# A change to a kernel

A Trainium2 kernel in Tile. Each change is traced through the code before it is run; then its result is given, and at the end why.

## The inputs

From the reference program:

~~~python
D_MODEL = 1024
BATCH = 1
SEQ = 1024
DEPTH = 2
N_MIXERS = 2
N_ATTN_LAYERS = (DEPTH + 1) // 2
N_HGRN_LAYERS = DEPTH // 2
ATT_HEADS = 16
ATT_HEAD_DIM = 64
ATT_KV_HEADS = 2
Q_LORA_RANK = 256
IDX_HEADS = 8
IDX_DIM = 128
INDEX_TOPK = 256
Q_BLOCK = 128
ATT_KV_DIM = ATT_KV_HEADS * ATT_HEAD_DIM
ATT_IN_DIM = Q_LORA_RANK + 2 * ATT_KV_DIM + IDX_DIM + IDX_HEADS
HGRN_EXPAND = 128
HGRN_HEADS = D_MODEL // HGRN_EXPAND
HGRN_F_DIM = HGRN_HEADS * HGRN_EXPAND
HGRN_V_DIM = D_MODEL // HGRN_HEADS
HGRN_CHUNK = 64
HGRN_IN_DIM = 2 * HGRN_F_DIM + D_MODEL + D_MODEL
D_FF = -(-8 * D_MODEL // (3 * 256)) * 256
ROPE_THETA = 500000.0
ATT_ROT_DIM = ATT_HEAD_DIM // 4
IDX_ROT_DIM = IDX_DIM // 4
DEEPNORM_ALPHA = (2 * DEPTH) ** 0.25
DEEPNORM_BETA = (8 * DEPTH) ** -0.25
LN_EPS = 1e-5
RMS_EPS = 1e-6
kernel_name = "dsa_hgrn2_interleaved_deepnorm"
~~~

The reference program's inputs, by name, type and shape:

~~~text
x: float32 [1, 1024, 1024]
positions: int32 [1, 1024]
att_w_in: float32 [1, 1024, 648]
att_g_cq: float32 [1, 256]
att_w_uq: float32 [1, 256, 1024]
att_w_iq: float32 [1, 256, 1024]
att_g_ik: float32 [1, 128]
att_b_ik: float32 [1, 128]
att_w_o: float32 [1, 1024, 1024]
hgrn_lb_logits: float32 [2, 1024]
hgrn_w_in: float32 [1, 1024, 4096]
hgrn_g_norm: float32 [1, 128]
hgrn_w_o: float32 [1, 1024, 1024]
ffn_w_gate: float32 [2, 1024, 2816]
ffn_w_up: float32 [2, 1024, 2816]
ffn_w_down: float32 [2, 2816, 1024]
ln_g: float32 [2, 2, 1024]
ln_b: float32 [2, 2, 1024]
~~~

## The kernel

This version passes the check below. Parts that the changes do not touch are left out, as marked.

~~~python
import math
from contextlib import ExitStack, contextmanager
import numpy as np
import concourse.bass as bass
from concourse import mybir
F32 = mybir.dt.float32
F32R = mybir.dt.float32r
BF16 = mybir.dt.bfloat16
F16 = mybir.dt.float16
I32 = mybir.dt.int32
U8 = mybir.dt.uint8
U16 = mybir.dt.uint16
AF = mybir.ActivationFunctionType
ALU = mybir.AluOpType
PSUM = bass.MemoryType.PSUM
P = 128
T = 1024
D = 1024
NT = T // P
KD = D // P
DFF = 2816
NFF = DFF // P
ALPHA = 4.0**0.25
LN_EPS = 1e-5
RMS_EPS = 1e-6
# ... lines 26 to 30 left out
    rest = decimal.Decimal("0.159154943091895335768883763372514362034459645740456448747667")
    parts = []
    for _ in range(4):
        e = math.floor(math.log2(float(rest)))
        scale = decimal.Decimal(2) ** (11 - e)
# ... lines 36 to 40 left out
class Core:
# ... lines 42 to 44 left out
        self.small = pools["small"]
        self.big = self.wa = self.gbp = None
        self.ident = ident
        self.resid = None
        self.n = 0
    @contextmanager
    def psum(self):
        tc = self.tc
        with (
            tc.tile_pool(name=self.name("psA"), bufs=4, space=PSUM, reuse_waits="tile") as self.psA,
            tc.tile_pool(name=self.name("psB"), bufs=2, space=PSUM, reuse_waits="tile") as self.psB,
            tc.tile_pool(name=self.name("psC"), bufs=2, space=PSUM, reuse_waits="tile") as self.psC,
        ):
            yield
    def name(self, s):
        self.n += 1
        return f"{s}_{self.n}"
    def tile(self, pool, shape, dt, tag, **kw):
        return pool.tile(shape, dt, tag=tag, name=self.name(tag), **kw)
    def ps_a(self):
        return [self.tile(self.psA, [P, 512], F32, "A") for _ in range(2)]
    def ps_b(self):
# ... lines 67 to 78 stand in the diff
        mm(out, a[0], b[1], start=False, stop=False)
        mm(out, a[1], b[0], start=False, stop=last)
    def rsqrt(self, x, n, scale, eps, tag):
        nc, v = self.nc, self.nc.vector
        h = self.tile(self.small, [P, n], F32, tag + "h")
        y = self.tile(self.small, [P, n], F32, tag + "y")
        t = self.tile(self.small, [P, n], F32, tag + "t")
        v.tensor_scalar(h, x, scale, eps, op0=ALU.mult, op1=ALU.add)
        v.tensor_scalar(y.bitcast(I32), h.bitcast(I32), -0.5, 1597463007.0, op0=ALU.mult, op1=ALU.add)
        for _ in range(3):
            v.tensor_tensor(t, y, y, op=ALU.mult)
            v.scalar_tensor_tensor(t, t, -0.5, h, op0=ALU.mult, op1=ALU.mult)
            v.scalar_tensor_tensor(y, t, 1.5, y, op0=ALU.add, op1=ALU.mult)
        return y
    def layer_norm(self, ts, g, b, engs=None):
# ... lines 94 to 96 left out
        for i, t in enumerate(ts):
            r = self.resid[:, t, :]
            st = self.tile(self.small, [P, 2, 6], F32, "lnst")
            for c in range(2):
                v.bn_stats(st[:, c, :], r[:, c * 512 : (c + 1) * 512])
            v.bn_aggr(mv[:, i, :], st.rearrange("p a b -> p (a b)"))
        rs = self.rsqrt(mv[:, :, 1], n, 1.0, LN_EPS, f"ln{n}")
        mr = self.tile(self.small, [P, n], F32, f"lnmr{n}")
        v.scalar_tensor_tensor(mr, mv[:, :, 0], -1.0, rs, op0=ALU.mult, op1=ALU.mult)
        for i, t in enumerate(ts):
            r = self.resid[:, t, :]
# ... lines 108 to 133 stand in the diff
            for c in range(2):
                ps = self.ps_c() if c or tail is not None else self.ps_b()
                for i, (h, w) in enumerate(parts):
                    ht = tuple(x[:, (off + n) * P : (off + n + 1) * P] for x in h)
                    wt = tuple(x[:, c * 512 : (c + 1) * 512] for x in w)
                    self.mm3(ps, ht, wt, i == 0, i == len(parts) - 1)
                r = self.resid[:, t, c * 512 : (c + 1) * 512]
                if first:
                    v.scalar_tensor_tensor(r, r, ALPHA, ps, op0=ALU.mult, op1=ALU.add)
                else:
                    v.tensor_tensor(r, r, ps, op=ALU.add)
            if tail is not None:
                tail(t)
    def row(self):
        return self.tile(self.gbp, [P, D], F32, "gb", bufs=2)
    def load_gb(self, g, b):
        gb = [self.row() for _ in range(2)]
# ... lines 151 to 355 stand in the diff
        self.nc.sync.dma_start(pt, pos)
        self.nc.sync.dma_start(it, inv.partition_broadcast(P))
        return pt, it
    def rope_tables(self, cp, wp, pt, it):
        nc, v = self.nc, self.nc.vector
        n = NT * 16
        pf = self.tile(wp, [P, NT], F32, "posf")
# ... lines 363 to 398 left out
    def rope(self, eng, pool, tag, x, half, cos, sin):
        nh = x.shape[1]
        shape = [P, nh, 2, half]
        xv = x.rearrange("p n (j h) -> p n j h", j=2)
# ... lines 403 to 405 left out
        eng.tensor_tensor(tmp, xv, bc(sin), op=ALU.mult)
        eng.tensor_tensor(xv, xv, bc(cos), op=ALU.mult)
        eng.tensor_tensor(xv[:, :, 0, :], xv[:, :, 0, :], tmp[:, :, 1, :], op=ALU.subtract)
        eng.tensor_tensor(xv[:, :, 1, :], xv[:, :, 1, :], tmp[:, :, 0, :], op=ALU.add)
    def split(self, hi, lo, x):
        self.nc.scalar.copy(hi, x)
        self.nc.vector.tensor_tensor(lo, x, hi.bitcast(F32), op=ALU.subtract)
    ORDER = (3, 4, 5, 2, 1, 7, 6)
    def raw(self, shape):
# ... lines 415 to 434 stand in the diff
        how = {1: (b11, b22, ALU.add), 2: b11, 3: (b12, b22, ALU.subtract), 4: (b21, b11, ALU.subtract), 5: b22,
               6: (b11, b12, ALU.add), 7: (b21, b22, ALU.add)}
        hi, lo = self.parts(self.xp, [P, 4, 256], n, "x")
        src = how[n]
        eng = gp if n in (4, 2, 7) else v
        if not isinstance(src, tuple):
            nc.scalar.copy(hi, src)
            eng.tensor_tensor(lo, src, hi.bitcast(F32), op=ALU.subtract)
        elif n in (6, 7):
            dst = b12 if n == 6 else b21
            v.tensor_tensor(dst, src[0], src[1], op=src[2])
            nc.scalar.copy(hi, dst)
            eng.tensor_tensor(lo, dst, hi.bitcast(F32), op=ALU.subtract)
        else:
            for i in range(2):
                sl = slice(2 * i, 2 * i + 2)
                x = self.raw([P, 2, 256])
                v.tensor_tensor(x, src[0][:, sl, :], src[1][:, sl, :], op=src[2])
# ... lines 453 to 462 stand in the diff
        how = {1: (a11, a22, ALU.add), 2: (a21, a22, ALU.add), 3: a11, 4: a22, 5: (a11, a12, ALU.add),
               6: (a21, a11, ALU.subtract), 7: (a12, a22, ALU.subtract)}
        hi, lo = self.parts(self.wp, [P, 512], n, "w")
# ... lines 466 to 581 stand in the diff
        with (
            tc.tile_pool(name="kv", bufs=1, side="right") as kvp,
            tc.tile_pool(name="qd", bufs=1, space=bass.MemoryType.DRAM) as qd,
        ):
            s = self.att = type("Att", (), {})()
            s.a = a
# ... lines 588 to 597 left out
            with (
                tc.tile_pool(name="cs", bufs=1) as csp,
                tc.tile_pool(name="at", bufs=1, reuse_waits="tile") as tp,
# ... lines 601 to 604 left out
            rp = ctx.enter_context(tc.tile_pool(name="res", bufs=1, reuse_waits="tile"))
            self.resid = self.tile(rp, [P, NT, D], F32, "resid")
            self.gbp = ctx.enter_context(tc.tile_pool(name="gb", bufs=1, reuse_waits="tile"))
            with (
                tc.tile_pool(name="wo", bufs=1, reuse_waits="tile") as self.big,
                tc.tile_pool(name="bt", bufs=1, reuse_waits="tile") as bp,
                tc.tile_pool(name="psL", bufs=2, space=PSUM, reuse_waits="tile") as s.psL,
                tc.tile_pool(name="psI", bufs=1, space=PSUM, reuse_waits="tile") as s.psI,
                tc.tile_pool(name="psT", bufs=2, space=PSUM, reuse_waits="tile") as s.psT,
                tc.tile_pool(name="psO", bufs=2, space=PSUM, reuse_waits="tile") as s.psO,
                tc.tile_pool(name="psW", bufs=1, space=PSUM, reuse_waits="tile") as s.psW,
# ... lines 616 to 621 left out
        nc, v, gp, s = self.nc, self.nc.vector, self.nc.gpsimd, self.att
        a = s.a
        IN = 648
        xs, xin = {}, {}
# ... lines 626 to 629 left out
        pos, inv = self.rope_load(tp, a["pos"], a["inv"])
        wq, wk = [
            [tuple(self.tile(ap, [P, 1024], F32R, f"{n}{c}{k}") for c in "hl") for k in range(2)]
# ... lines 633 to 636 left out
        slots = [(tp, "qx", 2)] * 2 + [(s.sel, f"sc{i}", 1) for i in (3, 2, 1, 0)]
        def raw(i, n):
            pool, tag, bufs = slots[i % len(slots)]
            return self.tile(pool, [P, n], F32, tag, bufs=bufs)
# ... lines 641 to 644 left out
        gcq = self.tile(ap, [P, 256], F32, "gcq")
        gik = self.tile(ap, [P, P], F32, "gik")
        bik = self.tile(ap, [P, P], F32, "bik")
        for d, n in ((gcq, "gcq"), (gik, "gik"), (bik, "bik")):
            nc.sync.dma_start(d, a[n].partition_broadcast(P))
        def part(h, l, r, eng=gp):
# ... lines 651 to 694 left out
            sq = self.tile(tp, [P, 2], F32, "sq", bufs=2)
# ... lines 696 to 705 left out
            kk = self.tile(tp, [P, 2, 2, 2, 64], F32, "kk")
# ... lines 707 to 798 left out
        S = (j + 1) * P
        return (1, S) if S <= 512 else (2, S // 2)
    def index(self, j):
        nc, v, gp, s = self.nc, self.nc.vector, self.nc.gpsimd, self.att
        bp = s.sel
        nch, n = self.chunks(j)
        S = nch * n
        sc = self.tile(bp, [P, S], F32, f"sc{j % 4}")
        def load(k):
            raw = self.tile(bp, [P, P], F32, "itr", bufs=2)
            nc.sync.dma_start(raw, s.ids[j][:, k, :])
            it = [self.tile(bp, [P, P], F32R, f"it{i}", bufs=3) for i in range(2)]
            nc.scalar.copy(it[0], raw)
            gp.tensor_tensor(it[1], raw, it[0].bitcast(F32), op=ALU.subtract)
            return it
# ... lines 814 to 846 left out
        nc, v, gp, s = self.nc, self.nc.vector, self.nc.gpsimd, self.att
# ... lines 848 to 881 left out
        hi = cand.bitcast(F32)
# ... lines 883 to 922 left out
        self.norms = []
        nc, v, gp, s = self.nc, self.nc.vector, self.nc.gpsimd, self.att
        wo, gb = [], []
        oh, ol = [[self.tile(self.big, [P, 4, T], F32R, f"{n}{i}") for i in range(2)] for n in ("xh", "xl")]
        def load(k):
            nc.sync.dma_start(self.resid[:, k, :], s.a["w_o"][k])
# ... lines 929 to 980 left out
        raw = self.tile(bp, [P, 4, P], F32, "qr", bufs=2)
# ... lines 982 to 992 left out
        S = nch * n
        hh = gi * 8 + h
# ... lines 995 to 1008 left out
        nc.scalar.activation(p, p, AF.Exp, bias=nm, scale=-1.0, accum_out=sm[:, h : h + 1])
        for s0 in range(0, j + 1, 4):
            m = min(4, j + 1 - s0)
            pt = self.tile(s.psT, [P, 512], F32, "T")
# ... lines 1013 to 1026 left out
    def heads_out(self, bp, gi, po, sm, oth, otl):
# ... lines 1028 to 1036 left out
        of = o.rearrange("p h d -> p (h d)")
        pt = self.tile(self.att.psO, [P, 512], F32, "O").rearrange("p (k c) -> p k c", k=4)
# ... lines 1039 to 1041 left out
    def att_out(self, j, o, wo, gb):
        for c in range(2):
            pw = self.tile(self.att.psW, [P, 512], F32, "W")
            for k in range(KD):
                ws = tuple(w[:, c * 512 : (c + 1) * 512] for w in wo[k])
                self.mm3(pw, (o[0][:, k, :], o[1][:, k, :]), ws, k == 0, k == KD - 1)
                if k % 2:
                    yield
            r = self.resid[:, j, c * 512 : (c + 1) * 512]
            self.nc.vector.scalar_tensor_tensor(r, r, ALPHA, pw, op0=ALU.mult, op1=ALU.add)
# ... lines 1052 to 1058 stand in the diff
        tc.tile_pool(name="const", bufs=1) as cp,
        tc.tile_pool(name="small", bufs=2) as small,
        ExitStack() as ctx,
    ):
        idt = cp.tile([P, P], F32, name="ident")
        nc.sync.dma_start(idt, ident)
        c = Core(tc, dict(small=small), idt)
        a = dict(pos=pos, inv=inv, gcq=gcq, gik=gik, bik=bik, w_in=w_in, w_uq=w_uq, w_iq=w_iq, w_o=w_o)
# ... lines 1067 to 1078 stand in the diff
             "0x1.fa8b84p-14", "0x1.be2188p-15", "0x1.88ec22p-16", "0x1.5a0f4ep-17", "0x1.30c94ep-18"]
def _layout(inputs):
    i = {k: np.asarray(v) for k, v in inputs.items()}
    def cols(w, n):
        lead = w.shape[:-2]
        w = w.reshape(*lead, KD, P, -1, n)
        m = len(lead)
# ... lines 1086 to 1096 stand in the diff
        x=i["x"][0],
        ident=np.eye(P, dtype=np.float32),
        lvl=lvl,
        inv=np.array([float.fromhex(f) for f in _INV_FREQ], np.float32),
        pos=i["positions"].reshape(NT, P).T,
        gcq=i["att_g_cq"][0],
        gik=i["att_g_ik"][0],
        bik=i["att_b_ik"][0],
        w_in=i["att_w_in"][0].reshape(KD, P, -1),
        w_uq=i["att_w_uq"][0].reshape(2, P, D),
# ... lines 1107 to 1116 stand in the diff
        lnb=i["ln_b"],
    )
def kernel(**inputs):
    import numpy as _np
    import concourse.bacc as _bacc
    import concourse.tile as _tile
# ... lines 1123 to 1127 left out
    for name in _ARGS:
        a = _np.ascontiguousarray(laid[name])
        arrays[f"in_{name}_dram"] = a
        args.append(nc.dram_tensor(f"in_{name}_dram", a.shape, _mybir.dt.from_np(a.dtype), kind="ExternalInput").ap())
    for i, (shape, dtype) in enumerate(_OUTS):
        dt = _mybir.dt.from_np(_np.dtype(dtype))
        args.append(nc.dram_tensor(f"out_{i}_dram", shape, dt, kind="ExternalOutput").ap())
# ... lines 1135 to 1140 left out
~~~

## The check

Each version is built for the chip and then run in the instruction-level simulator with its race detector on. The run must end, and the outputs must be finite and agree with the reference within bounds. A version can fail by a data race, a semaphore race, a deadlock, NaN or inf, wrong values, a read of memory that it has not written, or a refusal by the build. The simulator fills memory that was never written with NaN and refuses most reads of bytes that still belong to an earlier tile. Tile gives a tile its slot at its first write; tiles of one tag take their slots in the order in which the code first writes them, while other ready work may be reordered; a deadlock over slots is found when the kernel is built.

## Change 1, to the kernel above

~~~diff
--- before.py
+++ after.py
@@ -67,12 +67,6 @@
         return self.tile(self.psB, [P, 512], F32, "B")
     def ps_c(self):
         return self.tile(self.psC, [P, 512], F32, "C")
-    def alloc_xT(self):
-        self.xh, self.xl = zip(
-            *([self.tile(self.big, [P, 4, T], F32R, f"x{c}{i}") for c in "hl"] for i in range(2))
-        )
-    def xt(self, k, lo, hi):
-        return self.xh[k // 4][:, k % 4, lo:hi], self.xl[k // 4][:, k % 4, lo:hi]
     def mm3(self, out, a, b, first, last):
         mm = self.nc.tensor.matmul
         mm(out, a[0], b[0], start=first, stop=False)
@@ -108,26 +102,15 @@
             self.nc.scalar.activation(r, r, AF.Identity, bias=mr[:, i : i + 1], scale=rs[:, i : i + 1])
             (engs[i] if engs else self.nc.gpsimd).tensor_tensor(r, r, g, op=ALU.mult)
             v.tensor_tensor(r, r, b, op=ALU.add)
-    def transpose_x(self, t):
-        for i in range(2):
-            ps = self.ps_b().rearrange("p (k c) -> p k c", k=4)
-            for k in range(4):
-                c = (4 * i + k) * P
-                self.nc.tensor.transpose(ps[:, k, :], self.resid[:, t, c : c + P], self.ident)
-            hi = self.xh[i][:, :, t * P : (t + 1) * P]
-            lo = self.xl[i][:, :, t * P : (t + 1) * P]
-            self.nc.scalar.copy(hi, ps)
-            self.nc.vector.tensor_tensor(lo, ps, hi.bitcast(F32), op=ALU.subtract)
-    def weight(self, pool, src, tag, raw, kt=None, eng=None):
+    def weight(self, parts, src, raw, eng=None):
         nc = self.nc
-        hi = self.tile(pool, [P, 1024], F32R, tag + "h")
-        lo = self.tile(pool, [P, 1024], F32R, tag + "l")
-        nc.sync.dma_start(raw, src)
-        nc.scalar.copy(hi, raw)
-        (eng or nc.gpsimd).tensor_tensor(lo, raw, hi.bitcast(F32), op=ALU.subtract)
-        if kt is None:
-            return hi, lo
-        return tuple(w.rearrange("p (a b) -> p a b", a=kt) for w in (hi, lo))
+        n = D // len(raw)
+        for i, x in enumerate(raw):
+            sl = slice(i * n, (i + 1) * n)
+            nc.sync.dma_start(x, src[:, sl])
+            nc.scalar.copy(parts[0][:, sl], x)
+            (eng or nc.gpsimd).tensor_tensor(parts[1][:, sl], x, parts[0][:, sl].bitcast(F32), op=ALU.subtract)
+        return parts
     def down(self, parts, tiles, first, tail, off=0):
         v = self.nc.vector
         for n, t in enumerate(tiles):
@@ -151,205 +134,6 @@
         for d, src in zip(gb, (g, b)):
             self.nc.sync.dma_start(d, src.partition_broadcast(P))
         return gb
-    def proj(self, out, w, lo, hi):
-        for k in range(KD):
-            self.mm3(out, (w[0][:, k, :], w[1][:, k, :]), self.xt(k, lo, hi), k == 0, k == KD - 1)
-    def hgrn(self, lbl, wqf, wig, wo, gn, lvl, g, b, norms):
-        nc, tc, v = self.nc, self.tc, self.nc.vector
-        HB = 512
-        NB = HB // P
-        with ExitStack() as ctx:
-            def pool(name, bufs=1):
-                return ctx.enter_context(tc.tile_pool(name=name, bufs=bufs, reuse_waits="tile"))
-            self.big, self.wa = pool("xT"), pool("wa", 4)
-            vps, hps, ops = [pool("hgv0")], [pool("hgh0")], [pool("hgo1")]
-            vps.append(pool("hgv1"))
-            hps.append(pool("hgh1"))
-            ops = [pool("hgo0")] + ops + [pool("hgo2")]
-            cp, dp, rp = pool("hgc"), pool("hgd"), pool("hgr")
-            NH = 8
-            self.alloc_xT()
-            for t in range(NT - len(norms)):
-                self.transpose_x(t)
-            lt = self.tile(cp, [P, 2, NH], F32, "lbl")
-            nc.sync.dma_start(lt, lbl)
-            gnt = self.tile(cp, [P, P], F32, "gnorm")
-            nc.sync.dma_start(gnt, gn.partition_broadcast(P))
-            lv = self.tile(cp, [P, 8, P], U8, "lvl")
-            lvi = self.tile(dp, [P, 8, P], I32, "dh")
-            nc.sync.dma_start(lvi, lvl)
-            v.tensor_copy(lv, lvi)
-            m = self.tile(cp, [P, NH], F32, "lbm")
-            v.tensor_tensor(m, lt[:, 0, :], lt[:, 1, :], op=ALU.max)
-            for i in range(2):
-                v.tensor_tensor(lt[:, i, :], lt[:, i, :], m, op=ALU.subtract)
-            nc.scalar.activation(lt, lt, AF.Exp)
-            v.tensor_tensor(m, lt[:, 0, :], lt[:, 1, :], op=ALU.add)
-            v.reciprocal(m, m)
-            for i in range(2):
-                v.tensor_tensor(lt[:, i, :], lt[:, i, :], m, op=ALU.mult)
-            lb = self.tile(cp, [P, NH], F32, "lb")
-            v.tensor_tensor(lb, lt[:, 0, :], lt[:, 1, :], op=ALU.add)
-            v.tensor_tensor(lb, lb, lt[:, 0, :], op=ALU.subtract)
-            oml = self.tile(cp, [P, NH], F32, "oml")
-            v.tensor_scalar(oml, lb, -1.0, 1.0, op0=ALU.mult, op1=ALU.add)
-            gb = None
-            todo = []
-            heads = {}
-            def load(h):
-                raw = self.row
-                if h == 0:
-                    slots = iter([self.tile(vp, [P, D], F32, tag) for vp in vps for tag in ("vt", "gs")])
-                    raw = lambda: next(slots)
-                qf = [self.weight(self.wa, wqf[i, h], "w", raw(), KD) for i in range(2)]
-                ig = [self.weight(self.wa, wig[h, i], "w", raw(), 4) for i in range(2)]
-                vt, gs = (self.tile(vps[h % 2], [P, NT, P], F32, tag) for tag in ("vt", "gs"))
-                heads[h] = qf, ig, vt, gs
-            def project(h, s):
-                if s == 0:
-                    load(h)
-                ps = self.ps_a()
-                for y, w in zip(ps, heads[h][0]):
-                    self.proj(y, w, s * HB, (s + 1) * HB)
-                return ps
-            def gates(h, s):
-                _, ig, vt, gs = heads[h]
-                ps = [y.rearrange("p (t j c) -> p t j c", t=2, j=2) for y in self.ps_a()]
-                for i in range(NB):
-                    t = NB * s + i
-                    for k in range(KD):
-                        w = ig[k // 4]
-                        self.mm3(
-                            ps[i // 2][:, i % 2],
-                            self.xt(k, t * P, (t + 1) * P),
-                            (w[0][:, k % 4, :], w[1][:, k % 4, :]),
-                            k == 0,
-                            k == KD - 1,
-                        )
-                for i, y in enumerate(ps):
-                    sl = slice(NB * s + 2 * i, NB * s + 2 * i + 2)
-                    nc.scalar.copy(vt[:, sl, :], y[:, :, 0, :])
-                    nc.scalar.activation(gs[:, sl, :], y[:, :, 1, :], AF.Sigmoid)
-                    v.tensor_tensor(gs[:, sl, :], gs[:, sl, :], y[:, :, 1, :], op=ALU.mult)
-                    gn2 = gnt.rearrange("p (o c) -> p o c", o=1).to_broadcast([P, 2, P])
-                    nc.gpsimd.tensor_tensor(gs[:, sl, :], gs[:, sl, :], gn2, op=ALU.mult)
-            S = None
-            ps = project(0, 0)
-            for h, s in [(h, s) for h in range(NH) for s in range(2)]:
-                _, _, vt, gs = heads[h]
-                if s == 0:
-                    S = None
-                early = bool(norms)
-                if early:
-                    gates(h, s)
-                    for n in range(len(norms), 0, -1):
-                        norms.pop(0)()
-                        self.transpose_x(NT - n)
-                if todo:
-                    self.down(*todo.pop())
-                if s == 0:
-                    dw = self.weight(dp, wo[h], "d", self.row())
-                q, pf, kk, sf = (self.tile(hps[s], [P, HB], F32, tag) for tag in ("q", "pf", "k", "sf"))
-                nc.scalar.activation(q, ps[0], AF.Sigmoid)
-                v.tensor_tensor(q, q, ps[0], op=ALU.mult)
-                nc.scalar.activation(pf, ps[1], AF.Sigmoid)
-                v.tensor_scalar(pf, pf, oml[:, h : h + 1], lb[:, h : h + 1], op0=ALU.mult, op1=ALU.add)
-                v.tensor_scalar(kk, pf, -1.0, 1.0, op0=ALU.mult, op1=ALU.add)
-                nc.gpsimd.memset(sf, 1.0)
-                at = self.tile(rp, [P, NB, P], F32, "at", bufs=2)
-                def scores(a, c, lev):
-                    pl = self.ps_b().rearrange("p (t c) -> p t c", t=NB)
-                    H = (1 << lev) // 2
-                    rows, cols = slice(0, P - H), slice(H, P)
-                    for n in range(NB):
-                        m = n * P
-                        lhs, rhs = a[:, m : m + P - H], c[:, m + H : m + P]
-                        nc.tensor.matmul(pl[rows, n, cols], lhs, rhs, start=True, stop=True)
-                    o = (rows, slice(0, NB), cols)
-                    mask = lv[rows, lev : lev + 1, cols].to_broadcast([P - H, NB, P - H])
-                    if lev == 0:
-                        v.tensor_tensor(at, pl, mask, op=ALU.mult)
-                    elif lev == 7:
-                        v.tensor_copy(at[o], pl[o])
-                    else:
-                        v.copy_predicated(at[o], mask, pl[o])
-                scores(kk, q, 0)
-                for lev in range(1, 8):
-                    H = 1 << (lev - 1)
-                    view = lambda x: x.rearrange("p (n j h) -> p n j h", j=2, h=H)
-                    x = self.tile(rp, [P, HB], F32, "x", bufs=2)
-                    xv, kv, qv, pv, sv = (view(y) for y in (x, kk, q, pf, sf))
-                    nb = HB // (2 * H)
-                    if lev == 1:
-                        nc.scalar.copy(xv[:, :, 0, :], kv[:, :, 0, :])
-                    else:
-                        v.tensor_tensor(xv[:, :, 0, :], kv[:, :, 0, :], sv[:, :, 0, :], op=ALU.mult)
-                    v.tensor_tensor(xv[:, :, 1, :], qv[:, :, 1, :], pv[:, :, 1, :], op=ALU.mult)
-                    scores(x, x, lev)
-                    ends = [pv[:, :, j, H - 1 : H].to_broadcast([P, nb, H]) for j in range(2)]
-                    if lev == 1:
-                        nc.scalar.copy(sv[:, :, 0, :], pv[:, :, 1, :])
-                    else:
-                        v.tensor_tensor(sv[:, :, 0, :], sv[:, :, 0, :], ends[1], op=ALU.mult)
-                    v.tensor_tensor(pv[:, :, 1, :], pv[:, :, 1, :], ends[0], op=ALU.mult)
-                v.tensor_tensor(kk, kk, sf, op=ALU.mult)
-                v.tensor_tensor(q, q, pf, op=ALU.mult)
-                if (h, s) != (NH - 1, 1):
-                    ps = project(h + s, 1 - s)
-                if not early:
-                    gates(h, s)
-                pk = self.ps_c().rearrange("p (t c) -> p t c", t=NB)
-                for n in range(NB):
-                    nc.tensor.transpose(pk[:, n, :], kk[:, n * P : (n + 1) * P], self.ident)
-                kt = self.tile(rp, [P, NB, P], F32, "kt")
-                nc.scalar.copy(kt, pk)
-                pd = self.ps_c().rearrange("p (t c) -> p t c", t=NB)
-                for n in range(NB):
-                    nc.tensor.matmul(pd[:, n, :], kt[:, n, :], vt[:, s * NB + n, :], start=True, stop=True)
-                st = self.tile(rp, [P, NB, P], F32, "st", bufs=2)
-                states = [S] + [st[:, n, :] for n in range(NB)]
-                for n in range(NB):
-                    if states[n] is None:
-                        v.tensor_copy(states[n + 1], pd[:, n, :])
-                    else:
-                        e = pf[:, (n + 1) * P - 1 : (n + 1) * P]
-                        v.scalar_tensor_tensor(
-                            states[n + 1], states[n], e, pd[:, n, :], op0=ALU.mult, op1=ALU.add
-                        )
-                S = states[NB]
-                po = self.ps_c().rearrange("p (t c) -> p t c", t=NB)
-                sq = self.tile(self.small, [P, NB], F32, "rmq")
-                for n in range(NB):
-                    nc.tensor.matmul(
-                        po[:, n, :], at[:, n, :], vt[:, s * NB + n, :], start=True, stop=states[n] is None
-                    )
-                    if states[n] is not None:
-                        nc.tensor.matmul(
-                            po[:, n, :], q[:, n * P : (n + 1) * P], states[n], start=False, stop=True
-                        )
-                for n in range(NB):
-                    nc.scalar.activation(
-                        kk[:, n * P : (n + 1) * P], po[:, n, :], AF.Square, accum_out=sq[:, n : n + 1]
-                    )
-                on = self.tile(rp, [P, NB, P], F32, "on")
-                v.tensor_tensor(on, po, gs[:, s * NB : (s + 1) * NB, :], op=ALU.mult)
-                rs = self.rsqrt(sq, NB, 1.0 / P, RMS_EPS, "rm")
-                for n in range(NB):
-                    nc.scalar.activation(on[:, n, :], on[:, n, :], AF.Copy, scale=rs[:, n : n + 1])
-                pt = self.ps_c()
-                for n in range(NB):
-                    nc.tensor.transpose(pt[:, n * P : (n + 1) * P], on[:, n, :], self.ident)
-                oh, ol = (self.tile(ops[(2 * h + s) % 3], [P, HB], F32R, tag) for tag in ("oh", "ol"))
-                self.split(oh, ol, pt)
-                last = None
-                if h == NH - 1:
-                    if gb is None:
-                        gb = self.load_gb(g, b)
-                    norm = lambda t: self.layer_norm([t], *gb)
-                    last = (lambda t: norms.append(lambda: norm(t))) if s else norm
-                todo.append(([((oh, ol), dw)], range(s * NB, (s + 1) * NB), h == 0, last))
-            self.down(*todo.pop())
-        return norms
     def rope_load(self, wp, pos, inv):
         pt = self.tile(wp, [P, NT], I32, "pos")
         it = self.tile(wp, [P, 16], F32, "inv")
@@ -415,20 +199,20 @@
         return self.tile(self.fp, shape, F32, "raw", bufs=2)
     def parts(self, pool, shape, n, tag):
         return tuple(self.tile(pool, shape, F32R, f"{tag}{c}{n}") for c in "hl")
-    def blocks(self, s):
+    def slot(self, n, shape=(P, D), dt=F32):
+        return self.tile(self.fp, list(shape), dt, f"f{n // 2}{n % 2}")
+    def blocks(self, s, ps):
         nc = self.nc
-        self.f = f = [[self.tile(self.fp, [P, 4, 256], F32, f"f{i}{j}") for j in range(2)] for i in range(2)]
+        self.f = f = [[self.slot(2 * i + j, (P, 4, 256)) for j in range(2)] for i in range(2)]
         for c in range(2):
             for j in range(2):
                 t = 4 * s + 2 * j + c
-                ps2 = [self.ps_b(), self.ps_b()] if s else self.ps_a()
                 for i in range(2):
-                    ps = ps2[i].rearrange("p (k c) -> p k c", k=4)
+                    y = ps().rearrange("p (k c) -> p k c", k=4)
                     for k in range(4):
                         o = (4 * i + k) * P
-                        nc.tensor.transpose(ps[:, k, :], self.resid[:, t, o : o + P], self.ident)
-                    dst = f[i][j][:, :, c * P : (c + 1) * P]
-                    nc.scalar.copy(dst, ps)
+                        nc.tensor.transpose(y[:, k, :], self.resid[:, t, o : o + P], self.ident)
+                    nc.scalar.copy(f[i][j][:, :, c * P : (c + 1) * P], y)
     def tokens(self, n):
         nc, v, gp = self.nc, self.nc.vector, self.nc.gpsimd
         (b11, b12), (b21, b22) = self.f
@@ -453,10 +237,12 @@
                 nc.scalar.copy(hi[:, sl, :], x)
                 eng.tensor_tensor(lo[:, sl, :], x, hi[:, sl, :].bitcast(F32), op=ALU.subtract)
         return hi, lo
-    def ffn_load(self, wgu, f):
-        w = self.tile(self.gup, [P, 2, 2, 512], F32, "wgu", bufs=2)
-        self.nc.sync.dma_start(w.rearrange("p a b c -> p (a b c)"), wgu[f])
-        return w
+    def load_unit(self):
+        if self.queue:
+            w = self.tile(self.gup, [P, 2, 2, 512], F32, "wgu", bufs=2)
+            s, src = self.queue.pop(0)
+            self.nc.sync.dma_start(w.rearrange("p a b c -> p (a b c)"), src)
+            self.raws.append((s, w))
     def weights(self, w, ops, n):
         nc, v, gp = self.nc, self.nc.vector, self.nc.gpsimd
         a11, a12, a21, a22 = (w[:, i, j, :] for i in range(2) for j in range(2))
@@ -466,116 +252,279 @@
         src = how[n]
         if isinstance(src, tuple):
             raw = self.raw([P, 512])
-            v.tensor_tensor(raw, src[0], src[1], op=src[2])
+            (gp if n in self.pool_sums else v).tensor_tensor(raw, src[0], src[1], op=src[2])
             src = raw
         nc.scalar.copy(hi, src)
-        (v if n == 6 else gp).tensor_tensor(lo, src, hi.bitcast(F32), op=ALU.subtract)
+        (v if n in self.vector_lows else gp).tensor_tensor(lo, src, hi.bitcast(F32), op=ALU.subtract)
         ops[n] = tuple(x.rearrange("p (k c) -> p k c", k=4) for x in (hi, lo))
     def product(self, out, n, ops):
         for k in range(4):
             self.mm3(out, tuple(x[:, k, :] for x in ops[n]), tuple(x[:, k, :] for x in self.xs[n]), k == 0, k == 3)
-    def unit(self, ops, nxt):
-        nc, v, gp = self.nc, self.nc.vector, self.nc.gpsimd
+    def unit(self, pq, r, use=None):
+        nc, v = self.nc, self.nc.vector
+        cur, ops, xs = self.ops, {}, self.xs
+        s = self.raws.pop(0)[0]
+        more = self.raws
+        if more and more[0][0] != s:
+            xs = {}
         def pair(a, b):
             ps = self.tile(self.psA, [P, 2, 256], F32, "A")
             for i, n in enumerate((a, b)):
                 if n:
-                    self.product(ps[:, i, :], n, ops)
+                    self.product(ps[:, i, :], n, cur)
             return ps
-        def t(tag):
-            return self.tile(self.wp, [P, 2, 256], F32, tag)
+        def nxt(*ns):
+            for n in ns:
+                if more:
+                    self.weights(more[0][1], ops, n)
+                    if n not in xs:
+                        xs[n] = self.tokens(n)
         m34 = pair(3, 4)
-        c = t("c34")
+        c = self.tile(self.wp, [P, 2, 256], F32, "c34")
         nc.scalar.copy(c, m34)
-        nxt(3)
-        nxt(4)
+        nxt(3, 4)
         m52 = pair(5, 2)
-        r, pq = t("r"), t("pq")
         v.tensor_tensor(r, c, m52, op=ALU.add)
         v.tensor_tensor(pq[:, 0, :], c[:, 1, :], m52[:, 0, :], op=ALU.subtract)
         v.tensor_tensor(pq[:, 1, :], c[:, 0, :], m52[:, 1, :], op=ALU.subtract)
-        nxt(5)
-        nxt(2)
+        nxt(5, 2)
         m1 = pair(1, None)
         v.tensor_tensor(pq, pq, m1[:, 0:1, :].to_broadcast([P, 2, 256]), op=ALU.add)
         nxt(1)
         m76 = pair(7, 6)
         v.tensor_tensor(pq, pq, m76, op=ALU.add)
-        sg = c
-        nc.scalar.activation(sg[:, 0, :], pq[:, 0, :], AF.Silu)
-        nc.scalar.activation(sg[:, 1, :], r[:, 0, :], AF.Silu)
-        v.tensor_tensor(sg[:, 0, :], sg[:, 0, :], r[:, 1, :], op=ALU.mult)
-        v.tensor_tensor(sg[:, 1, :], sg[:, 1, :], pq[:, 1, :], op=ALU.mult)
-        nxt(7)
-        nxt(6)
-        sg = sg.rearrange("p a b -> p (a b)")
-        hh = self.tile(self.wp, [P, 512], F32R, "hh", bufs=4)
-        hl = self.tile(self.wp, [P, 512], F32R, "hl", bufs=4)
-        nc.scalar.copy(hh, sg)
-        v.tensor_tensor(hl, sg, hh.bitcast(F32), op=ALU.subtract)
-        return hh, hl
-    def ffn(self, wgu, wd, g, b, order, before=(), tail=None):
+        if use:
+            use(c)
+        nxt(7, 6)
+        self.ops, self.xs = ops, xs
+        self.load_unit()
+    @contextmanager
+    def dense(self, wgu, hw):
+        self.queue = [(s, w[f]) for w in (wgu[0], hw, wgu[1]) for s in range(2) for f in range(w.shape[0])]
+        self.raws, self.ops, self.xs, self.todo = [], {}, {}, []
+        self.pool_sums, self.vector_lows = (), (6,)
         with ExitStack() as ctx:
-            for n in order:
-                pool = self.tc.tile_pool(name=self.name(n), bufs=3 if n == "dp" else 1, reuse_waits="tile")
-                setattr(self, n, ctx.enter_context(pool))
-            return self.ffn_halves(wgu, wd, g, b, before, tail)
-    def ffn_halves(self, wgu, wd, g, b, before, tail):
-        seq = [(s, f) for s in range(2) for f in range(NFF)]
-        raws = [self.ffn_load(wgu, f) for _, f in seq[:2]]
-        ops = {}
-        gb = None
-        todo, pend, norms = [], [], list(before)
-        def norm(ts, engs=None):
-            self.layer_norm(ts, *gb, engs)
-            if tail is not None:
-                for t in ts:
-                    tail(t)
-        def later(t):
-            norms.append(lambda: norm([t]))
+            for n in ("xp", "wp", "fp", "gup"):
+                setattr(self, n, ctx.enter_context(self.tc.tile_pool(name=n, bufs=1, reuse_waits="tile")))
+            self.load_unit()
+            self.load_unit()
+            self.blocks(0, lambda: self.tile(self.psA, [P, 512], F32, "A"))
+            for n in self.ORDER:
+                self.weights(self.raws[0][1], self.ops, n)
+                self.xs[n] = self.tokens(n)
+            yield
+    def later(self, ts, g, b):
+        gb = self.load_gb(g, b)
+        for t in ts:
+            self.norms.append(lambda t=t: self.layer_norm([t], *gb))
+    def ffn(self, wd, g, b, tail=None):
+        with self.tc.tile_pool(name=self.name("ff"), bufs=1, reuse_waits="tile") as pool:
+            for s in range(2):
+                self.ffn_half(pool, s, wd, g, b, tail)
+    def ffn_half(self, pool, s, wd, g, b, tail):
+        nc, v, todo = self.nc, self.nc.vector, self.todo
+        pend = []
+        gb = []
         def last(t):
             if t % 2:
-                norm([t - 1, t], (self.nc.vector, self.nc.gpsimd))
-        for u, (s, f) in enumerate(seq):
-            if u == 0:
-                self.blocks(0)
-                self.xs = {}
-                for n in self.ORDER:
-                    self.weights(raws[0], ops, n)
-                    self.xs[n] = self.tokens(n)
-            if (s, f) == (0, NFF - 2):
-                self.blocks(1)
-            cur, ops = ops, {}
-            more = u + 1 < len(seq)
-            xs = self.xs if (s, f) != (0, NFF - 1) else {}
-            def nxt(n, ops=ops):
-                if more:
-                    self.weights(raws[1], ops, n)
-                    if n not in xs:
-                        xs[n] = self.tokens(n)
-            raw = self.row() if (s, f) in seq[NFF - 2 : NFF] else self.tile(self.fp, [P, D], F32, f"f{f % 2}0")
-            dw = self.weight(self.dp, wd[f], "d", raw, eng=self.nc.vector)
-            h = self.unit(cur, nxt)
-            self.xs = xs
-            raws.pop(0)
-            if u + 2 < len(seq):
-                raws.append(self.ffn_load(wgu, seq[u + 2][1]))
+                self.layer_norm([t - 1, t], *gb, (nc.vector, nc.gpsimd))
+                tail(t - 1)
+                tail(t)
+        end = last if s and tail is not None else None
+        for f in range(NFF):
+            final = f == NFF - 1
+            if f == NFF - 2 and end is None:
+                self.blocks(1 - s, self.ps_b)
+            raw = self.row() if f >= NFF - 2 and end is None else self.slot(f % 2 * 2)
+            dw = tuple(self.tile(pool, [P, D], F32R, tag, bufs=3) for tag in ("dh", "dl"))
+            self.weight(dw, wd[f], [raw], nc.vector)
+            pq, r = (self.tile(pool, [P, 2, 256], F32, tag) for tag in ("pq", "r"))
+            h = tuple(self.tile(pool, [P, 512], F32R, tag, bufs=4) for tag in ("hh", "hl"))
+            def use(sg):
+                nc.scalar.activation(sg[:, 0, :], pq[:, 0, :], AF.Silu)
+                nc.scalar.activation(sg[:, 1, :], r[:, 0, :], AF.Silu)
+                v.tensor_tensor(sg[:, 0, :], sg[:, 0, :], r[:, 1, :], op=ALU.mult)
+                v.tensor_tensor(sg[:, 1, :], sg[:, 1, :], pq[:, 1, :], op=ALU.mult)
+                self.act = sg.rearrange("p a b -> p (a b)")
+            self.unit(pq, r, use)
+            self.split(*h, self.act)
             if todo:
                 self.down(*todo.pop(0))
-            if norms and f > 0:
-                norms.pop(0)()
+            if self.norms and f > 0:
+                self.norms.pop(0)()
             pend.append((h, dw))
             if f % 2:
-                if f == NFF - 1 and gb is None:
-                    gb = self.load_gb(g, b)
-                end = (last if s and tail is not None else later) if f == NFF - 1 else None
+                if final and end is not None:
+                    gb.extend(self.load_gb(g, b))
                 for i in range(2):
-                    todo.append((pend, range(4 * s + 2 * i, 4 * s + 2 * i + 2), f == 1, end, 2 * i))
+                    tiles = range(4 * s + 2 * i, 4 * s + 2 * i + 2)
+                    todo.append((pend, tiles, f == 1, end if final else None, 2 * i))
                 pend = []
-            if f == NFF - 1:
+            if final:
                 while todo:
                     self.down(*todo.pop(0))
-        return norms
+        if end is None:
+            self.later(range(4 * s, 4 * s + 4), g, b)
+    def hgrn(self, lbl, wo, gn, lvl, g, b):
+        with self.tc.tile_pool(name="hg", bufs=1, reuse_waits="tile") as pool:
+            self.hg = pool
+            self.hgrn_consts(pool, lbl, gn, lvl)
+            for s in range(2):
+                self.hgrn_half(s, wo, g, b)
+    def hgrn_consts(self, pool, lbl, gn, lvl):
+        nc, v, gp = self.nc, self.nc.vector, self.nc.gpsimd
+        NH = 8
+        self.qf = self.gates(pool, "qf")
+        lt = self.tile(pool, [P, 2, NH], F32, "lbl")
+        nc.sync.dma_start(lt, lbl)
+        self.gnc = self.tile(pool, [P, 1], F32, "gnorm")
+        nc.sync.dma_start(self.gnc, gn)
+        self.lv = self.tile(pool, [P, 8, P], U8, "lvl")
+        lvi = self.slot(1, [P, 8, P], I32)
+        nc.sync.dma_start(lvi, lvl)
+        gp.tensor_copy(self.lv, lvi)
+        m = self.tile(pool, [P, NH], F32, "lbm")
+        v.tensor_tensor(m, lt[:, 0, :], lt[:, 1, :], op=ALU.max)
+        for i in range(2):
+            v.tensor_tensor(lt[:, i, :], lt[:, i, :], m, op=ALU.subtract)
+        nc.scalar.activation(lt, lt, AF.Exp)
+        v.tensor_tensor(m, lt[:, 0, :], lt[:, 1, :], op=ALU.add)
+        v.reciprocal(m, m)
+        for i in range(2):
+            v.tensor_tensor(lt[:, i, :], lt[:, i, :], m, op=ALU.mult)
+        self.lb = self.tile(pool, [P, NH], F32, "lb")
+        v.tensor_tensor(self.lb, lt[:, 0, :], lt[:, 1, :], op=ALU.add)
+        v.tensor_tensor(self.lb, self.lb, lt[:, 0, :], op=ALU.subtract)
+        self.oml = self.tile(pool, [P, NH], F32, "oml")
+        v.tensor_scalar(self.oml, self.lb, -1.0, 1.0, op0=ALU.mult, op1=ALU.add)
+        self.S = self.tile(pool, [P, NH, P], F32, "S")
+    def gates(self, pool, tag):
+        x = self.tile(pool, [P, 4, 256], F32, tag)
+        self.unit(x[:, 0::3, :], x[:, 1:3, :])
+        return x.rearrange("p (a b) c -> p a (b c)", a=2)
+    def hgrn_half(self, s, wo, g, b):
+        nc, v, gp, pool, todo, lv = self.nc, self.nc.vector, self.nc.gpsimd, self.hg, self.todo, self.lv
+        HB = 512
+        NB = HB // P
+        NH = 8
+        for h in range(NH):
+            if todo:
+                self.down(*todo.pop(0))
+            if self.norms and h > 0:
+                self.norms.pop(0)()
+            if h < NH - 1:
+                dw = self.weight((self.slot(2, dt=F32R), self.slot(3, dt=F32R)), wo[h], [self.slot(h % 2)])
+            else:
+                dw = tuple(self.tile(self.gbp, [P, D], F32R, "gb", bufs=2) for _ in range(2))
+                self.weight(dw, wo[h], [self.raw([P, 512]) for _ in range(2)])
+                self.blocks(1 - s, self.ps_c)
+            q, pf = self.qf[:, 0, :], self.qf[:, 1, :]
+            def new():
+                return tuple(self.tile(pool, [P, HB], F32, tag, bufs=3) for tag in ("k", "qd"))
+            kk, qd = new()
+            nc.scalar.activation(kk, q, AF.Sigmoid)
+            v.tensor_tensor(q, q, kk, op=ALU.mult)
+            nc.scalar.activation(pf, pf, AF.Sigmoid)
+            v.tensor_scalar(pf, pf, self.oml[:, h : h + 1], self.lb[:, h : h + 1], op0=ALU.mult, op1=ALU.add)
+            v.tensor_scalar(kk, pf, -1.0, 1.0, op0=ALU.mult, op1=ALU.add)
+            v.tensor_tensor(qd, q, pf, op=ALU.mult)
+            at = self.tile(pool, [P, NB, P], F32, "at")
+            pairs = lambda x: x.rearrange("p t (n j) -> p t n j", j=2)
+            for i in range(2):
+                y = self.tile(pool, [P, 2, 192], F32, "y")
+                qv, fv = (pairs(x.rearrange("p (t c) -> p t c", c=P)[:, 2 * i : 2 * i + 2]) for x in (q, qd))
+                yv = pairs(y[:, :, :P])
+                nc.scalar.copy(yv[:, :, :, 0], qv[:, :, :, 0])
+                nc.scalar.copy(y[:, :, P:], qv[:, :, :, 1])
+                nc.scalar.copy(yv[:, :, :, 1], fv[:, :, :, 1])
+                pl = self.ps_b()[:, :384].rearrange("p (t c) -> p t c", t=2)
+                for n in range(2):
+                    m = (2 * i + n) * P
+                    nc.tensor.matmul(pl[:, n, :], kk[:, m : m + P], y[:, n, :], start=True, stop=True)
+                o = at[:, 2 * i : 2 * i + 2, :]
+                v.tensor_tensor(o, pl[:, :, :P], lv[:, 0:1, :].to_broadcast([P, 2, P]), op=ALU.mult)
+                mask = lv[:, 1:2, :64].to_broadcast([P, 2, 64])
+                v.copy_predicated(pairs(o)[:, :, :, 1], mask, pl[:, :, P:])
+            tot, rest = pf, self.tile(pool, [P, HB], F32, "tt")
+            for lev in range(1, 8):
+                H = 1 << (lev - 1)
+                if lev > 1:
+                    pl = self.ps_b().rearrange("p (t c) -> p t c", t=NB)
+                    rows, cols = slice(0, P - H), slice(H, P)
+                    for n in range(NB):
+                        m = n * P
+                        lhs, rhs = kk[:, m : m + P - H], qd[:, m + H : m + P]
+                        nc.tensor.matmul(pl[rows, n, cols], lhs, rhs, start=True, stop=True)
+                    o = (rows, slice(0, NB), cols)
+                    if lev == 7:
+                        v.tensor_copy(at[o], pl[o])
+                    else:
+                        mask = lv[rows, lev : lev + 1, cols].to_broadcast([P - H, NB, P - H])
+                        v.copy_predicated(at[o], mask, pl[o])
+                nb = HB // (2 * H)
+                ends = tot.rearrange("p (n j) -> p n j", j=2)
+                ke, qe = (ends[:, :, j : j + 1].to_broadcast([P, nb, H]) for j in (1, 0))
+                old = kk, qd
+                kk, qd = new()
+                kv, qv, ko, qo = (x.rearrange("p (n j h) -> p n j h", j=2, h=H) for x in (kk, qd, *old))
+                v.tensor_tensor(kv[:, :, 0, :], ko[:, :, 0, :], ke, op=ALU.mult)
+                v.tensor_tensor(qv[:, :, 1, :], qo[:, :, 1, :], qe, op=ALU.mult)
+                nc.scalar.copy(kv[:, :, 1, :], ko[:, :, 1, :])
+                nc.scalar.copy(qv[:, :, 0, :], qo[:, :, 0, :])
+                tot, rest = rest[:, :nb], rest[:, nb:]
+                gp.tensor_tensor(tot, ends[:, :, 0], ends[:, :, 1], op=ALU.mult)
+            if h < NH - 1:
+                self.qf = self.gates(pool, "qf")
+            vg = self.gates(pool, "vg")
+            gs = vg[:, 1, :]
+            sg = self.tile(self.wp, [P, HB], F32, "c34")
+            nc.scalar.activation(sg, gs, AF.Sigmoid)
+            gp.tensor_tensor(gs, gs, sg, op=ALU.mult)
+            if h == NH - 1 and s == 0:
+                self.qf = self.gates(pool, "qf")
+            pv = self.ps_c().rearrange("p (t c) -> p t c", t=NB)
+            for n in range(NB):
+                nc.tensor.transpose(pv[:, n, :], vg[:, 0, n * P : (n + 1) * P], self.ident)
+            vt = self.tile(pool, [P, NB, P], F32, "vt")
+            nc.scalar.copy(vt, pv)
+            NS = NB - s
+            pk = self.ps_c().rearrange("p (t c) -> p t c", t=NB)
+            for n in range(NS):
+                nc.tensor.transpose(pk[:, n, :], kk[:, n * P : (n + 1) * P], self.ident)
+            kt = self.tile(pool, [P, NB, P], F32, "kt")
+            nc.scalar.copy(kt[:, :NS, :], pk[:, :NS, :])
+            pd = self.ps_c().rearrange("p (t c) -> p t c", t=NB)
+            for n in range(NS):
+                nc.tensor.matmul(pd[:, n, :], kt[:, n, :], vt[:, n, :], start=True, stop=True)
+            st = self.tile(pool, [P, NB - 1, P], F32, "st")
+            states = [self.S[:, h, :] if s else None] + [st[:, n, :] for n in range(NB - 1)] + [self.S[:, h, :]]
+            for n in range(NS):
+                if states[n] is None:
+                    v.tensor_copy(states[n + 1], pd[:, n, :])
+                else:
+                    e = tot[:, n : n + 1]
+                    v.scalar_tensor_tensor(states[n + 1], states[n], e, pd[:, n, :], op0=ALU.mult, op1=ALU.add)
+            po = self.ps_c().rearrange("p (t c) -> p t c", t=NB)
+            sq = self.tile(self.small, [P, NB], F32, "rmq")
+            for n in range(NB):
+                nc.tensor.matmul(po[:, n, :], at[:, n, :], vt[:, n, :], start=True, stop=states[n] is None)
+                if states[n] is not None:
+                    nc.tensor.matmul(po[:, n, :], qd[:, n * P : (n + 1) * P], states[n], start=False, stop=True)
+            for n in range(NB):
+                nc.scalar.activation(vt[:, n, :], po[:, n, :], AF.Square, accum_out=sq[:, n : n + 1])
+            rs = self.rsqrt(sq, NB, 1.0 / P, RMS_EPS, "rm")
+            on = self.tile(pool, [P, NB, P], F32, "kt")
+            for n in range(NB):
+                nc.scalar.activation(on[:, n, :], po[:, n, :], AF.Copy, scale=rs[:, n : n + 1])
+            pt = self.ps_c()
+            for n in range(NB):
+                nc.tensor.transpose(pt[:, n * P : (n + 1) * P], on[:, n, :], self.ident)
+            v.scalar_tensor_tensor(gs, pt, self.gnc, gs, op0=ALU.mult, op1=ALU.mult)
+            oh, ol = (self.tile(pool, [P, HB], F32R, tag) for tag in ("oh", "ol"))
+            self.split(oh, ol, gs)
+            todo.append(([((oh, ol), dw)], range(s * NB, (s + 1) * NB), h == 0, None))
+        self.down(*todo.pop(0))
+        self.later(range(s * NB, (s + 1) * NB), g, b)
     def attention(self, ctx, a, x, g, b):
         nc, tc, v = self.nc, self.tc, self.nc.vector
         NH, IH = 16, 8
@@ -1052,7 +1001,7 @@
         self.norms.append(lambda: self.layer_norm([j], *gb))
         if j < NT - 1:
             self.norms.pop()()
-def kernel_body(tc, x, ident, lvl, inv, pos, gcq, gik, bik, w_in, w_uq, w_iq, w_o, lbl, wqf, wig, hwo, gn,
+def kernel_body(tc, x, ident, lvl, inv, pos, gcq, gik, bik, w_in, w_uq, w_iq, w_o, lbl, hw, hwo, gn,
                       wgu, wd, lng, lnb, out):
     nc = tc.nc
     with (
@@ -1067,12 +1016,11 @@
         c.attention(ctx, a, x, lng[0, 0], lnb[0, 0])
         def store(t):
             nc.sync.dma_start(out[t * P : (t + 1) * P, :], c.resid[:, t, :])
-        with c.psum():
-            norms = c.ffn(wgu[0], wd[0], lng[0, 1], lnb[0, 1], ("xp", "dp", "wp", "fp", "gup"), before=c.norms)
-            norms = c.hgrn(lbl, wqf, wig, hwo, gn, lvl, lng[1, 0], lnb[1, 0], norms)
-            c.ffn(wgu[1], wd[1], lng[1, 1], lnb[1, 1], ("xp", "gup", "fp", "wp", "dp"), norms, tail=store)
-_ARGS = ["x", "ident", "lvl", "inv", "pos", "gcq", "gik", "bik", "w_in", "w_uq", "w_iq", "w_o", "lbl", "wqf", "wig",
-         "hwo", "gn", "wgu", "wd", "lng", "lnb"]
+        with c.psum(), c.dense(wgu, hw):
+            c.ffn(wd[0], lng[0, 1], lnb[0, 1])
+            c.hgrn(lbl, hwo, gn, lvl, lng[1, 0], lnb[1, 0])
+            c.ffn(wd[1], lng[1, 1], lnb[1, 1], tail=store)
+_ARGS = ["x", "ident", "lvl", "inv", "pos", "gcq", "gik", "bik", "w_in", "w_uq", "w_iq", "w_o", "lbl", "hw", "hwo", "gn", "wgu", "wd", "lng", "lnb"]
 _OUTS = [((1, T, D), "float32")]
 _INV_FREQ = ["0x1p+0", "0x1.c2ef76p-2", "0x1.8d275ep-3", "0x1.5dc95ap-4", "0x1.341190p-5", "0x1.0f5386p-6",
              "0x1.ddee9cp-8", "0x1.a4ee40p-9", "0x1.72ba44p-10", "0x1.46831ap-11", "0x1.1f91f0p-12",
@@ -1086,11 +1034,13 @@
         w = w.transpose(*range(m), m + 2, m + 1, m, m + 3)
         return w.reshape(*lead, -1, P, KD * n)
     hw = i["hgrn_w_in"][0]
-    ig = hw[:, 2 * D :].reshape(2, 4, P, 2, D // P, P).transpose(4, 0, 2, 1, 3, 5).reshape(D // P, 2, P, 1024)
+    qf, ig = (np.concatenate([cols(w, P) for w in np.split(m, 2, 1)], 2) for m in np.split(hw, 2, 1))
+    order = [qf[0]] + [w for h in range(D // P - 1) for w in (qf[h + 1], ig[h])] + [ig[D // P - 1]]
     s, t = np.arange(P)[:, None], np.arange(P)[None, :]
     lvl = np.zeros((P, 8, P), np.int32)
-    lvl[:, 0] = s == t
-    for n in range(1, 8):
+    lvl[:, 0] = (s % 2 == 0) & (t // 2 == s // 2)
+    lvl[:, 1] = 2 * t + 1 == s
+    for n in range(2, 8):
         h = 1 << (n - 1)
         lvl[:, n] = (s // (2 * h) == t // (2 * h)) & (s // h % 2 == 0) & (t // h % 2 == 1)
     return dict(
@@ -1107,10 +1057,9 @@
         w_iq=i["att_w_iq"][0].reshape(2, P, D),
         w_o=i["att_w_o"][0].reshape(KD, P, D),
         lbl=i["hgrn_lb_logits"].reshape(2, D // P, P).transpose(2, 0, 1),
-        wqf=np.stack([cols(hw[:, :D], P), cols(hw[:, D : 2 * D], P)]),
-        wig=ig,
+        hw=np.stack(order),
         hwo=i["hgrn_w_o"][0].reshape(D // P, P, D),
-        gn=i["hgrn_g_norm"][0],
+        gn=i["hgrn_g_norm"][0][:, None],
         wgu=np.concatenate([cols(i["ffn_w_gate"], P), cols(i["ffn_w_up"], P)], 3),
         wd=i["ffn_w_down"].reshape(2, NFF, P, D),
         lng=i["ln_g"],
~~~

### Trace

1. Hunks in order.
   - `alloc_xT`, `xt` and `transpose_x` go. `weight` takes given parts and raw slices.
   - `proj` and the old `hgrn` go.
   - `slot` names tags f00..f11 of `fp`. `blocks` takes a PSUM allocator.
   - `load_unit` takes entries from `self.queue`, tag wgu, bufs=2.
   - `unit(pq, r, use)` writes its results to caller tiles.
   - `dense` opens xp, wp, fp, gup once. `later` queues norms. `ffn`/`ffn_half` use pool ff (dh, dl, pq, r, hh, hl).
   - The new `hgrn` uses pool hg and tags f, raw and gb.
   - `kernel_body`, `_ARGS` and `_layout` change hw, lvl and gn.

2. Queue count. `dense` queues 22+22 for wgu[0], 16+16 for hw and 22+22 for wgu[1]. In hgrn, `hgrn_consts` runs one unit (qf[0]). Half 0 runs 7x2 for h=0..6, then vg and qf at h=7. Half 1 runs 14+1. The total is 1+16+15=32, equal to 2x16. `order` is qf0, (qf1, ig0), ..., ig7, and the calls follow it. At the last trips `if self.queue` and `if more` stop both loads. The counts agree.

3. Token changes of half. In ffn half 0, f=20 runs `self.blocks(1 - s, self.ps_b)`, and at f=21 `more[0][0] != s` empties xs, so tokens come from the new f slots. Half 1 reloads tiles 0..3 at f=20, whose norms ran at f=1..4. In hgrn half 0, h=7 loads tiles 4..7, normed at h=1..4. In half 1, h=7 loads tiles 0..3, queued by `later` at the end of half 0 and normed at h=1..4. No stale residual is read.

4. Can the shared slots lock? `raw` in ffn uses slot 0 or 2 for f<20 and the gb rows for f=20, 21. The gb rows held by norm closures are last read at f=4. In hgrn `dw` takes f10/f11, and `self.down(*todo.pop(0))` at the top of the next head reads the old pair before the new pair is written. At h=7 `dw` moves to the two gb buffers, free since h=4, and `blocks` takes the f slots after down(6). The end-of-half `down` precedes `load_gb`. For these f, raw and gb slots every earlier reader comes before the next writer in code, so no cycle appears among them.

5. `gates` view. x[:, 0::3] is rows 0 and 3 for pq, and x[:, 1:3] is rows 1 and 2 for r. The old use pairs silu(pq0) with r1 and silu(r0) with pq1. Thus the first matrix is rows 0, 1 and the second rows 2, 3. The rearrange `(a b)` with a=2 gives exactly that.

6. HGRN levels. `rest` has 512 columns and uses 256+128+64+32+16+8+4=508. After level 7 `tot` is [P,4], used as `tot[:, n : n + 1]`. Mask 0 covers s even, t in its pair. Mask 1 has 2t+1==s, applied to the odd-t columns from y's last 64 columns. Those hold q without decay, so the diagonal of odd rows is covered. Even s, odd t uses qd=q*pf, as needed. Levels 2..7 follow the old masks.

7. States. In half 0, NS=4 and the last state is self.S[:, h, :]. In half 1, NS=3, states 1..3 are st[0..2], and state 0 is S. The `po` loop reads states 0..3 only. The unwritten fourth slice of kt is not read. All bytes have writers.

8. Engines. gpsimd operands (`gs`, `sg`, `tot`, `ends`, `lv`) are all SBUF. The last `v.scalar_tensor_tensor(gs, pt, self.gnc, gs...)` has one PSUM tensor, and the Trainium skill's PSUM page limits VectorE to one such tensor input, so it holds. `gn` is now [128,1], matching gnc, and `pt` is channel by token.

9. Space in an ffn: xp 14x4=56 KiB, wp 28+2=30, fp 16+4=20, gup 16, ff 24+4+16=44, in all 166. Before: 56+24(dp)+50(wp)+20+16=166. The peak is unchanged. For hg: qf 4, vg 4, k 6, qd 6, at 2, y 1.5, tt 2, vt 2, kt 2, st 1.5, oh/ol 4, S 4, lvl 1, about 40 with crumbs, below 44. It fits. PSUM is 4+2+2=8 banks as before.

10. Who writes `out`? Before, `norm` called `tail(t)` for every tile, through `later` in half 0 and `last` in half 1. Now the only calls are `tail(t - 1)` and `tail(t)` inside `last`. `end = last if s and tail is not None else None` gives None at s=0. Half 0 of the final ffn then takes `self.later(range(4 * s, 4 * s + 4), g, b)`.

11. Does `later` store? Its closure is `lambda t=t: self.layer_norm([t], *gb)`, with no tail. `layer_norm` ends at `v.tensor_tensor(r, r, b, op=ALU.add)`. Its left-out lines come before the loops, and it receives no tail. In half 1 the four norms run at f=1..4 and only update resid tiles 0..3.

12. Could `last` reach them? In half 1 the tiles are `range(4 * s + 2 * i, 4 * s + 2 * i + 2)` with s=1, that is 4, 5 and 6, 7. So `last(5)` stores 4 and 5, and `last(7)` stores 6 and 7. `store(t)` writes out[t*128:(t+1)*128], so rows 512..1023 are written. `kernel_body` issues nothing after the final ffn. Rows 0..511 of `out` have no DMA at all.

13. Result. DRAM that was never written holds NaN in the simulator, and no kernel instruction reads those rows, so no read refusal precedes. The host's comparison sees NaN in half of the output. This is certain on every schedule. The remaining risks are a slot deadlock at build or a dependency surprise in the strided views, and steps 4 to 9 found none. The forecast is NaN in the output, with wrong values only if the output buffer happened to be prefilled.

Verdict before the run: it produces NaN or inf (chance of passing: 4 in 100).

### Result

The version produced NaN or inf.

~~~text
output 0 (1, 1024, 1024): relative error nan (under 2e-2 is asked for); farthest at (0, 0, 0): nan for -0.2678731083869934; 524288 of 1048576 elements are not finite
~~~

## Trying a fix

Steps 10 to 12 found this fault: the closures queued by `later` never call the tail, so `store` runs for tiles 4 to 7 only. The 524288 elements that are not finite are exactly the 512 missing rows of 1024, and the NaN at (0, 0, 0) lies in them.

~~~diff
--- before.py
+++ after.py
@@ -314,8 +314,12 @@
                 self.xs[n] = self.tokens(n)
             yield
-    def later(self, ts, g, b):
+    def later(self, ts, g, b, tail=None):
         gb = self.load_gb(g, b)
+        def norm(t):
+            self.layer_norm([t], *gb)
+            if tail is not None:
+                tail(t)
         for t in ts:
-            self.norms.append(lambda t=t: self.layer_norm([t], *gb))
+            self.norms.append(lambda t=t: norm(t))
     def ffn(self, wd, g, b, tail=None):
         with self.tc.tile_pool(name=self.name("ff"), bufs=1, reuse_waits="tile") as pool:
@@ -365,5 +369,5 @@
                     self.down(*todo.pop(0))
         if end is None:
-            self.later(range(4 * s, 4 * s + 4), g, b)
+            self.later(range(4 * s, 4 * s + 4), g, b, tail)
     def hgrn(self, lbl, wo, gn, lvl, g, b):
         with self.tc.tile_pool(name="hg", bufs=1, reuse_waits="tile") as pool:
~~~

Tiles 0 to 3 are now stored at f=1 to 4 of the last half, after their final norm, and `last` stores tiles 4 to 7, so each row is written once. The first `ffn` and `hgrn` pass no tail. No tile is added, so the space is unchanged. The remaining risk is a wrong value that the NaN hid, in the new level masks or state chain; recounting both turned up none. Chance of passing: 92 in 100.

The patched version passed the check.

The run confirms that every row of `out` is now stored and agrees with the reference within the bounds, so no wrong value was hidden behind the NaN; the patched version was not run on a chip. The patch cures the fault: it restores the `tail(t)` that the removed `norm` made, and gives up nothing of the change. The other caller, `hgrn_half`, passes no `tail` and needs none.

## Why change 1 failed

The deciding rule comes from the code and from the check: an output row that no DMA writes keeps the simulator's NaN fill. Before the change, the removed `norm` protected these rows, since both `later` and `last` went through it and it called `tail(t)` after each tile's norm. By the code a chip would be harmed too: half of the output would hold whatever the buffer held before.

The trace in hindsight. The forecast was right, and by the real cause. Step 10 decided it, with steps 11 and 12 closing the two ways out. Recounted, the queue's 32 hgrn units, the 508 columns of `rest`, 166 KiB in an ffn before and after, and about 40 KiB for the hg pool all hold. One sentence of step 4 is too wide: the gb rows serve as `raw` at f=20 and 21 only where `end is None`, so the last half of the last `ffn` keeps slots 0 and 2 there. That half calls no `blocks`, so the slip changes nothing. Step 11 touched the left-out head of `layer_norm`, but rested on its receiving no tail. The patched version keeps the slots, views, masks and states of steps 2 to 9 unchanged, so its pass settles those doubts in the simulator only.

To carry over. When a change moves deferred work from one closure to another, list every call the old closure made, here `tail(t)`, and count which tiles of the output still get a store on each branch.
